# A change to a kernel

A Trainium2 kernel in raw Bass. Each change is traced through the code before it is run; then its result is given, and at the end why.

## The inputs

From the reference program:

~~~python
D_MODEL = 1024
BATCH = 1
SEQ = 512
DEPTH = 2
GRID_W = 64
CTX_LEN = 256
N_MIXERS = 2
NORM_EPS = 1e-6
MLA_HEADS = 8
QK_NOPE = 128
QK_ROPE = 64
V_DIM = 128
Q_LORA = 256
KV_LORA = 128
MLA_WIDTH = MLA_HEADS * V_DIM
MLA_IN_WIDTH = Q_LORA + KV_LORA + QK_ROPE + MLA_WIDTH
ROPE_AXIS_DIM = QK_ROPE // 2
ROPE_THETA = 10000.0
Q_BLOCK = 128
FOURIER_WIDTH = D_MODEL
FOURIER_GROUPS = 8
FOURIER_GROUP_DIM = FOURIER_WIDTH // FOURIER_GROUPS
N_MLA_LAYERS = (DEPTH + 1) // 2
N_FOURIER_LAYERS = DEPTH // 2
ADA_STD = 0.5 * D_MODEL ** -0.5
DEPTH_2 = 1
MOBA_HEADS = 8
MOBA_HEAD_DIM = 64
MOBA_BLOCK = 256
MOBA_TOPK = 3
MOBA_Q_CHUNK = 32
GLA_HEADS = 4
GLA_DK = D_MODEL // 2 // GLA_HEADS
GLA_DV = D_MODEL // GLA_HEADS
GLA_GATE_RANK = 16
GLA_GATE_TAU = 16.0
GLA_CHUNK = 64
T5_BUCKETS = 32
T5_MAX_DIST = 128
D_FF = 4 * D_MODEL
EPS = 1e-6
MOBA_WIDTH = MOBA_HEADS * MOBA_HEAD_DIM
GLA_K_WIDTH = GLA_HEADS * GLA_DK
GLA_V_WIDTH = GLA_HEADS * GLA_DV
D_IN = sum(IN_SPLIT_SIZES)
def setup_inputs(seed=0):
    out = dict(first_inputs(seed))
    for name, value in second_inputs(seed + 1).items():
        if name != "x":
            out[name + "_2"] = value
    return out
def setup_inputs(seed=0):
    import zlib
    import numpy as np
    out = dict(_drawn_inputs(seed))
    spreads = {}
    factors = {'ctx': 7.263,
     'norm_g': 8.0,
     'b_ada': 3.451,
     'mla_g_qa': 8.0,
     'mla_g_kva': 8.0,
     'moba_q_norm_g_2': 8.0,
     'moba_k_norm_g_2': 8.0,
     'gla_gate_bias_2': 4.037,
     'gla_out_norm_g_2': 3.493,
     't5_bias_2': 3.232}
    for name, (base, spread) in spreads.items():
        noise = np.random.default_rng([zlib.crc32(name.encode()), seed]).standard_normal(out[name].shape)
        drawn = base * np.exp(spread * noise) if base else spread * noise
        out[name] = jnp.asarray(drawn.astype(out[name].dtype))
    for name, factor in factors.items():
        out[name] = (out[name] * factor).astype(out[name].dtype)
    return out
~~~

## The kernel

This version passes the check below. Parts that the changes do not touch are left out, as marked.

~~~python
import math
from contextlib import ExitStack
import numpy as np
import concourse.bass as bass
from concourse import mybir
P = 128
T = 512
TC = 256
TK = T + TC
D = 1024
KC = D // P
TT = T // P
# ... lines 13 to 20 left out
GRID_W = 64
GROUP = 128
HALF = T // 2
MH = 8
MD = 64
BUCKETS = 32
MAX_DIST = 128
TOEP = T + P
# ... lines 29 to 35 left out
A0, G1, HD, MO, FG, FZ, FO, MV, MK, MS, BM, GK, GG, BG, WO, FF = (
# ... lines 37 to 40 left out
for _n, _r in VECS:
    ROW[_n] = sum(r for _, r in VECS[:len(ROW)])
NROWS = sum(r for _, r in VECS)
def shape_constants():
# ... lines 45 to 53 left out
    row = np.repeat(np.arange(T // GRID_W), GRID_W).astype(np.float32)
    col = np.tile(np.arange(GRID_W), T // GRID_W).astype(np.float32)
    cos, sin = [], []
    for pos in (row, col):
# ... lines 58 to 72 left out
    d = T - 1 - np.arange(TOEP)
    exact = BUCKETS // 2
    large = exact + (np.log(np.maximum(d, 1).astype(np.float32) / np.float32(exact))
                     / np.float32(math.log(MAX_DIST / exact)) * np.float32(BUCKETS - exact)).astype(np.int32)
    bucket = np.where(d < exact, np.maximum(d, 0), np.minimum(large, BUCKETS - 1))
    out["bucket_hot"] = ((np.arange(BUCKETS)[:, None] == bucket[None, :]) & (d >= 0)).astype(np.float32)
# ... lines 79 to 82 left out
        self.sem, self.base, self.k = sem, 0, 0
# ... lines 84 to 92 left out
def build(nc, d):
# ... lines 94 to 98 left out
    with ctx:
        KB = 1024
        BASE = 16512
        def at(name, kb, shape, dt=f32):
            return nc.alloc_sbuf_tensor_at(name, shape, dt, offset=BASE + int(kb * KB))
        def sem(name):
            return ctx.enter_context(nc.semaphore(name))
# ... lines 106 to 111 left out
        YH = at("y_hi", 88, [P, KC, T], f32r)
        YL = at("y_lo", 104, [P, KC, T], f32r)
        SG = at("gated", 120, [P, KC, T])
        MX = at("mixed", 136, [P, KC, T])
        IDENT = at("ident", 152, [P, P])
        WT, KS = at("token_sums", 152.5, [P, 8, 2]), at("mk_head_sums", 152.5625, [P, TT, MH])
        WM, RT, EW = at("token_mix", 152.6875, [P, TT]), at("token_rstd", 152.71875, [P, TT]), at("token_eps", 152.75, [P, TT])
        QR = at("mq_rstd", 152.8125, [P, 4, TT, 2])
        ONES = at("ones", 153, [P, P])
# ... lines 121 to 125 left out
        CACT = at("c_act", 154.5625, [P, KC, 2])
# ... lines 127 to 135 left out
        ACC = at("sq_sum", 158, [P, T])
        SQ = at("squares", 160, [P, 2, T])
        E = at("stage", 164, [P, 2, T])
# ... lines 139 to 153 stand in the diff
        HOT = at("bucket_hot_sb", 184, [BUCKETS, TOEP])
        MROW = at("mask_row_sb", 187, [P, TOEP])
        BROW = at("bias_row", 190, [P, TOEP])
        T5 = at("t5", 193, [BUCKETS, MH])
        T5R = at("t5_spread", 193.125, [BUCKETS, P])
# ... lines 159 to 184 left out
        def m_slot(q):
            return slice(P * (q * (q + 1) // 2), P * ((q + 1) * (q + 2) // 2))
        BIAS = at("toeplitz_bias", 120, [P, MH, T])
        VH, VL = at("mv_hi", 168, [P, TT, T], f32r), at("mv_lo", 176, [P, TT, T], f32r)
        KH, KL = at("mk_hi", 184, [P, 4, T], f32r), at("mk_lo", 192, [P, 4, T], f32r)
        QH = [at(f"mq_hi{n}", kb, [P, T], f32r) for n, kb in enumerate((156, 162, 148, 164))]
        QLO = [at(f"mq_lo{n}", kb, [P, T], f32r) for n, kb in enumerate((158, 205, 150, 166))]
# ... lines 192 to 206 left out
        SALL = at("states", 176, [P, TT - 1, DV])
# ... lines 208 to 219 left out
        BDEC = at("block_decay", 154.75, [P, 2, TT])
# ... lines 221 to 224 left out
        PB = ctx.enter_context(nc.psum_tensor("psum", [P, 8 * T], f32))
        def bank(b, n=T, o=0):
            return PB[:, b * T + o:b * T + o + n]
# ... lines 228 to 239 left out
        def f(ap):
            return ap.bitcast(f32)
        raw_full = [sem(f"raw_full{s}") for s in range(2)]
        hi_done = sem("w_hi_done")
# ... lines 244 to 250 stand in the diff
        s_t5 = sem("t5_loaded")
        s_adaw = [sem("ada_loaded0"), sem("ada_loaded1")]
        ones_set = sem("ones_set")
        cols_t = sem("cols_transposed")
        cols_done = sem("cols_done")
        cact_done = sem("c_act_done")
# ... lines 257 to 266 stand in the diff
        bias_mm = sem("bias_mm")
        bias_row = sem("bias_row_done")
# ... lines 269 to 281 left out
        norm = {k: sem(f"norm_{k}") for k in ("h", "sq", "acc", "ss", "sqrt", "rstd", "e", "hi", "lo")}
        HALVES = (slice(0, HALF), slice(HALF, T))
        N0 = 4 + 2 * 4
        def so_far(n, k):
            if n == 0:
                return 0
            first = {"acc": N0 + 2, "h": N0, "sq": N0, "ss": 2, "sqrt": 2, "rstd": 2}.get(k, 2 * KC)
            return first + {"acc": KC + 2, "ss": 1, "sqrt": 1, "rstd": 1}.get(k, KC) * (n - 1)
# ... lines 290 to 311 left out
        kd_d, kd_x, kd_e, kd_t = sem("kdec_exponent"), sem("kdec_exp"), sem("kdec_done"), sem("kdec_turned")
        kd_hi, kd_lo = sem("kdec_hi_done"), sem("kdec_lo_done")
# ... lines 314 to 320 stand in the diff
        toep = nc.dram_tensor("bias_scratch", (MH, P, TOEP), f32)
        FTMP = at("ff_scaled", 176, [P, 2, T])
# ... lines 323 to 327 left out
            return t0 + j if i is None else per * i + (t0 + j)
        def u_stage(c):
# ... lines 330 to 338 stand in the diff
            return AACC[(0, 1, 2, 0, 0, 2, 0, 1)[r]][:]
        def ada_source(r):
# ... lines 341 to 360 left out
        K_GAIN = slice(ROW["k_norm"], ROW["k_norm"] + 1)
# ... lines 362 to 369 left out
        @block.sync
        def _(sp):
# ... lines 372 to 383 stand in the diff
                    sp.wait_ge(lo_done, tile_no(t0 - 1, i, j, per))
                sp.dma_start(RAW[:, j % 2, :].rearrange("p (k n) -> p k n", k=k), src.rearrange("(k p) n -> p k n", p=P))\
# ... lines 386 to 403 left out
            load_tile(A0, None, 0, d["mla_w_in"][:, 0:P], KC)
            load_tile(A0, None, 1, d["mla_w_in"][:, P:2 * P], KC)
            sp.dma_start(CTOK[:], d["ctx"].rearrange("(m p) n -> p m n", p=P)).then_inc(s_ctx, 16)
            sp.dma_start(COS[:], d["rope_cos"]).then_inc(s_mask, 16)
            sp.dma_start(SIN[:], d["rope_sin"]).then_inc(s_mask, 16)
            sp.dma_start(HPICK[:], d["head_pick"]).then_inc(s_mask, 16)
# ... lines 410 to 416 stand in the diff
            sp.wait_ge(x_t, KC)
            gate_load(1)
            gate_tile(0)
            gate_tile(1)
            sp.wait_ge(bias_row, 2)
            sp.dma_start(toep.ap().rearrange("h (a b) t -> (h a) b t", b=MH), BROW[:].unsqueeze(1).to_broadcast([P, MH, TOEP]))\
                .then_inc(bias_out, 16)
            gate_tile(2)
            gate_tile(3)
# ... lines 426 to 432 stand in the diff
            def head_weights(h):
                sp.wait_ge(lo_done, HD + h - 1)
# ... lines 435 to 455 left out
            out_tile(6)
            out_tile(7)
# ... lines 458 to 464 stand in the diff
            load(FO, 2, d["fno_w_out"], 0)
            w = d["w_in_2"]
            mw, kw, vw = MH * MD, GH * DK, GH * DV
            sp.wait_ge(f_lo, KC)
            sp.wait_ge(bias_out, 16)
            sp.dma_start(BIAS[:], bass.AP(toep, P - 1, [[TOEP - 1, P], [P * TOEP, MH], [1, T]])).then_inc(s_bias, 16)
# ... lines 471 to 479 left out
            sp.wait_ge(o_lo, HEADS + MH)
# ... lines 481 to 494 left out
            def quarter(i):
                for b in range(8):
                    c = slice(D * 3 + P * b, D * 3 + P * (b + 1)) if i is None else bass.ds(D * i + P * b, P)
                    load_tile(FF + 48 * (i is None) + (b // 4) * 4, i, b % 4, d["w_up_2"][:, c], KC, 16)
                for b in range(8):
                    r = slice(D * 3, D * 4) if i is None else bass.ds(D * i, D)
# ... lines 501 to 505 left out
            for m in range(2 * TT):
                sp.wait_ge(out_c, m + 1)
                half = slice((m // TT) * T, (m // TT + 1) * T)
# ... lines 509 to 511 left out
        def _(pool):
# ... lines 513 to 515 left out
            def clear_sum(n):
                pool.memset(ACC[:, 0:T // 2], 0.0).then_inc(norm["acc"], 1)
                pool.memset(ACC[:, T // 2:T], 0.0).then_inc(norm["acc"], 1)
                pool.wait_ge(norm["acc"], so_far(n, "acc") + 2)
            def add_square(n, c, slot):
                pool.wait_ge(norm["sq"], so_far(n, "sq") + c + 1)
                pool.wait_ge(norm["acc"], so_far(n, "acc") + c + 2)
                pool.tensor_tensor(ACC[:], ACC[:], SQ[:, slot, :], ALU.add).then_inc(norm["acc"], 1)
            for j in range(4):
                split_lo(A0, None, j)
# ... lines 526 to 538 left out
            def add_half_square(n, cols):
                pool.wait_ge(norm["sq"], n + 1)
                pool.wait_ge(norm["acc"], n + 2)
                pool.tensor_tensor(ACC[:, cols], ACC[:, cols], SQ[:, n % 2, cols], ALU.add).then_inc(norm["acc"], 1)
# ... lines 543 to 559 left out
            pool.wait_ge(ada_mm, ADA0 + 8)
            clear_sum(1)
            pool.memset(ACC2[:], 0.0).then_inc(s2_acc, 1)
            with pool.Fori(0, 2) as i:
                for j in range(4):
# ... lines 565 to 567 left out
                    pool.tensor_tensor(ACC2[:], ACC2[:], E[:, j % 2, :], ALU.add).then_inc(s2_acc, 1)
# ... lines 569 to 605 left out
        def _(act):
            def split_hi(t0, i, j, per=4):
                act.wait_ge(raw_full[j % 2], raw_count(t0, i, j, per))
                act.activation(WH[:, j, :], RAW[:, j % 2, :], ACT.Copy).then_inc(hi_done, 1)
# ... lines 610 to 616 left out
            act.wait_ge(ones_set, 2)
            act.activation(DUMMY[:, 0:1], EPST[:], ACT.Silu)
            def x_copy(c):
                act.wait_ge(x_t, c + 1)
                act.activation(HT[:, c, :], bank(c % 6), ACT.Copy).then_inc(x_copied, 1)
            for c in range(4):
                x_copy(c)
# ... lines 624 to 632 stand in the diff
                act.activation(JUNK[:], XTOK[:, m, :], ACT.Square, accum_out=RSC[:, m:m + 1]).then_inc(row_ss, 1)
            act.wait_ge(row_ss, TT)
            act.wait_ge(ones_set, 3)
# ... lines 636 to 652 stand in the diff
                act.activation(JUNK[:], CTOK[:, m, :], ACT.Square, accum_out=RSC[:, TT + m:TT + m + 1]).then_inc(row_ss, 1)
            act.wait_ge(row_ss, 7)
# ... lines 655 to 664 stand in the diff
                act.wait_ge(u0_e, KC + c + 1)
                act.activation(UCH[:, c, :], E[:, c % 2, 0:TC], ACT.Copy).then_inc(u0_hi, 1)
            for j in range(4):
# ... lines 668 to 671 left out
                elif j == 2:
# ... lines 673 to 679 left out
                split_hi(G1, None, j)
# ... lines 681 to 683 left out
            act.activation(RKV[:, 0:TC], bank(4, TC, TC), ACT.Sqrt, scale=1.0 / KVL, bias=EPST[:])
            act.activation(RKV[:, TC:TK], bank(6), ACT.Sqrt, scale=1.0 / KVL, bias=EPST[:]).then_inc(a_sqrt, 1)
            def head_hi(h):
# ... lines 687 to 693 stand in the diff
                if r < 4:
                    split_hi(G1 + 4, None, r)
                else:
# ... lines 697 to 701 left out
                elif r == 3:
                    act.wait_ge(a_n, 2)
                    act.activation(CQH[:], CQ[:], ACT.Copy).then_inc(a_hi, 1)
                elif r == 4:
                    act.wait_ge(a_n, 3)
                    act.activation(CKH[:], CK[:], ACT.Copy).then_inc(a_hi, 1)
            def unit(j, u):
                par, out = j % 2, unit_out(j, u)
                if u == ROPED:
                    act.wait_ge(un_e, j // 2 + 1)
                    rows = slice(ROPE * par, ROPE * (par + 1))
# ... lines 713 to 717 left out
                elif u == NOPED:
                    act.activation(QNH[:, par, :], out, ACT.Copy).then_inc(un_hi, 1)
                elif u == K_LAT:
                    act.activation(KNH[par][:, TC:TK], out, ACT.Copy).then_inc(un_hi, 1)
                elif u == K_CTX:
# ... lines 723 to 749 left out
            for j in range(HEADS):
# ... lines 751 to 777 left out
                elif j >= 5:
                    split_hi(MO, None, j - 5)
            unit(LAST, O_LAT)
            output(LAST)
            split_hi(MO, None, 3)
            act.activation(DUMMY[:, 0:1], EPST[:], ACT.Sqrt)
            def half_square(n, c, cols):
                act.wait_ge(norm["h"], n + 1)
                act.wait_ge(norm["acc"], n + 1)
# ... lines 787 to 797 left out
            for j in range(4):
                half_square(j, j, slice(0, T))
                split_hi(MO + 4, None, j)
# ... lines 801 to 804 left out
            split_hi(FG, None, 0)
            for j, chunks in ((1, (0, 1, 2)), (2, (3, 4, 5)), (3, (6, 7))):
# ... lines 807 to 809 left out
                split_hi(FG, None, j)
# ... lines 811 to 816 left out
            for j in range(4):
# ... lines 818 to 820 left out
                split_hi(FG + 4, None, j)
# ... lines 822 to 853 left out
            with act.Fori(0, 2) as i:
                for j in range(4):
                    c = 4 * i + j
                    act.wait_ge(norm["h"], so_far(1, "h") + c + 1)
                    act.wait_ge(norm["acc"], so_far(1, "acc") + c + 1)
# ... lines 859 to 981 left out
            with act.Fori(0, 2) as i:
# ... lines 983 to 986 left out
                def decays(hh):
# ... lines 988 to 991 left out
                    act.activation(DEC[:, hh, :].unsqueeze(2), BT[:, n, :].rearrange("p (n c) -> p n c", c=CH)[:, :, CH - 1:CH],
# ... lines 993 to 1004 left out
                def values(hh):
# ... lines 1006 to 1011 left out
                    for j in range(2 * hh, 2 * hh + 2):
                        split_hi(GK + 8, i, j, 12)
# ... lines 1014 to 1034 left out
                def out_gate(j):
                    act.wait_ge(tile_done, tile_no(GK + 9, i, j, 12))
                    act.activation(SG[:, 4 * i + j, :], bank(gate_out_bank(j)), ACT.Silu).then_inc(y_s, 1)
                    split_hi(GK + 12, i, j, 12)
# ... lines 1039 to 1062 left out
            for c in range(KC):
                act.wait_ge(on_done, 3 + c + 1)
                act.activation(YH[:, c, :], SG[:, c, :], ACT.Copy).then_inc(y_hi, 1)
            with act.Fori(0, 2) as i:
                for j in range(4):
                    act.wait_ge(tile_done, tile_no(GG + 1, i, j))
                    act.activation(GSIG[:, 4 * i + j, :], bank(4 + j), ACT.Sigmoid).then_inc(gg_s, 1)
                    split_hi(GG + 4, i, j)
            with act.Fori(0, 2) as i:
                for j in range(4):
                    c = 4 * i + j
                    act.wait_ge(tile_done, tile_no(BG + 1, i, j))
                    split_hi(BG + 4, i, j)
                    act.wait_ge(x_e, c + 1)
                    act.activation(UH[:, c, :], E[:, j % 2, :], ACT.Copy).then_inc(x_hi, 1)
            with act.Fori(0, 2) as i:
                for j in range(4):
                    c = 4 * i + j
                    act.wait_ge(norm["h"], so_far(2, "h") + c + 1)
                    act.wait_ge(norm["acc"], so_far(2, "acc") + c + 1)
# ... lines 1083 to 1085 left out
                    split_hi(WO + 4, i, j)
            root(2, 4)
            def quarter(i):
                t0 = FF + 48 * (i is None)
                at8 = lambda k: 24 + k if i is None else 8 * i + k
                for b in range(8):
# ... lines 1092 to 1096 left out
                    split_hi(t0 + (b // 4) * 4 + 4, i, j, 16)
# ... lines 1098 to 1100 left out
                for b in range(8 if i is not None else 4):
                    j = b % 4
                    act.wait_ge(tile_done, tile_no(t0 + 8 + (b // 4) * 4 + 1, i, j, 16))
                    split_hi(t0 + (b // 4) * 4 + 12, i, j, 16)
# ... lines 1105 to 1111 left out
        def _(v):
            steps = Steps(link_s)
            def link(ins):
                ins.then_inc(link_s, 1)
                steps.k += 1
                v.wait_ge(link_s, steps.now())
# ... lines 1118 to 1149 stand in the diff
            def first_modulation(half):
                chunks = slice(4 * half, 4 * half + 4)
# ... lines 1152 to 1154 left out
                v.tensor_tensor(two(ADAL[0][:, 0:16]), part[:, :, :, 0], bias, ALU.add)
                link(v.tensor_tensor(two(ADAC[:]), part[:, :, :, 1], bias, ALU.add))
                scales, weights = slice(KC + 4 * half, KC + 4 * half + 4), COLS[:, g0 + 4 * half:g0 + 4 * half + 4]
                v.scalar_tensor_tensor(MULL[0][:, chunks], ADAL[0][:, scales], 1.0, weights, ALU.add, ALU.mult)
                v.scalar_tensor_tensor(MULC[:, chunks], ADAC[:, scales], 1.0, weights, ALU.add, ALU.mult).then_inc(mod_done, 1)
                v.wait_ge(mod_done, half + 1)
            def lat_e(c):
                if c >= 3:
                    v.wait_ge(u0_lo, c - 2)
                v.scalar_tensor_tensor(u_stage(c), HT[:, c, :], MULL[0][:, c:c + 1], bank(3), ALU.mult, ALU.mult).then_inc(u0_e, 1)
            def lat_lo(c):
                v.wait_ge(u0_hi, c + 1)
                v.scalar_tensor_tensor(UL[:, c, :], u_stage(c), ADAL[0][:, c:c + 1], f(UH[:, c, :]), ALU.add, ALU.subtract).then_inc(u0_lo, 1)
            for half in range(2):
                v.wait_ge(ada_mm, ADA0 if half else 3)
                if half == 0:
                    v.wait_ge(rs_mm, 1)
                    v.wait_ge(x_copied, KC)
# ... lines 1173 to 1181 left out
            def ctx_e(c):
# ... lines 1183 to 1185 left out
                v.tensor_scalar(E[:, c % 2, 0:TC], turned_ctx(c), MULC[:, c:c + 1], ADAC[:, c:c + 1], ALU.mult, ALU.add).then_inc(u0_e, 1)
# ... lines 1187 to 1196 left out
            def rotate(out, src, tmp):
                v.tensor_tensor(out, src, COS[:], ALU.mult)
                link(v.stream_shuffle(tmp, src, swap))
                link(v.tensor_tensor(tmp, tmp, SIN[:], ALU.mult))
                return v.tensor_tensor(out, out, tmp, ALU.add)
            link(v.tensor_scalar(QGAIN[:], COLS[:, ROW["q_norm"]:ROW["q_norm"] + 1], MD ** -0.5, None, ALU.mult))
            link(v.tensor_scalar(COLS[:, ROW["g_qa"]:ROW["g_qa"] + 2], COLS[:, ROW["g_qa"]:ROW["g_qa"] + 2], MLA_SCALE, None, ALU.mult))
            def modulation(r, k0=0, k1=KC):
                if k0 == 0:
# ... lines 1206 to 1212 stand in the diff
                    into = acc if k == KC - 1 else part
                    if k:
                        ins = v.scalar_tensor_tensor(into, w[:, k, :], CACT[:, k, 0:1], part, ALU.mult, ALU.add)
                    else:
                        ins = v.tensor_scalar(into, w[:, k, :], CACT[:, k, 0:1], None, ALU.mult)
                    if k < KC - 1:
                        link(ins)
                    else:
                        ins.then_inc(ada_used, 1)
# ... lines 1222 to 1229 left out
            link(v.reciprocal(RQ[:], RQ[:]))
# ... lines 1231 to 1234 left out
            link(v.reciprocal(RKV[:], RKV[:]))
            v.scalar_tensor_tensor(CK[:], CK[:], COLS[:, gk:gk + 1], RKV[:], ALU.mult, ALU.mult).then_inc(a_n, 1)
            modulation(3)
            for n, (lo, hi, src) in enumerate(((KPL, KPH, KP), (CQL, CQH, CQ), (CKL, CKH, CK))):
                v.wait_ge(a_hi, n + 1)
                v.tensor_tensor(lo[:], src[:], f(hi[:]), ALU.subtract).then_inc(a_lo, 1)
            def unit(j, u):
# ... lines 1242 to 1245 left out
                elif u == NOPED:
                    v.tensor_tensor(QNL[:, par, :], out, f(QNH[:, par, :]), ALU.subtract).then_inc(un_lo, 1)
                elif u == ROPED:
                    hi, lo = slice(ROPE * par, ROPE * (par + 1)), slice(ROPE * (1 - par), ROPE * (2 - par))
                    v.tensor_tensor(QPS[lo, par, :], QPF[hi, :], f(QPS[hi, par, :]), ALU.subtract).then_inc(un_lo, 1)
                elif u == K_LAT:
                    v.tensor_tensor(KNL[par][:, TC:TK], out, f(KNH[par][:, TC:TK]), ALU.subtract).then_inc(un_lo, 1)
                elif u == K_CTX:
# ... lines 1254 to 1256 left out
            def scale(j, q):
                n, par = 4 * j + q, q % 2
                v.wait_ge(s_exp, n + 1)
                link(v.reciprocal(PSUM_[:, 2 + par:3 + par], PSUM_[:, par:par + 1]))
# ... lines 1261 to 1285 left out
            v.wait_ge(ada_mm, ADA0 + 4)
            mod = bank(5, 64).rearrange("p (c n) -> p c n", n=2)
            v.tensor_tensor(ADAL[0][:, 16:24], mod[:, 0:8, 0], COLS[:, b0 + 16:b0 + 24], ALU.add)
            link(v.tensor_tensor(ADAL[1][:, 0:8], mod[:, 8:16, 0], COLS[:, b0 + 24:b0 + 32], ALU.add))
# ... lines 1290 to 1338 left out
            def attention_added(c, out, cols):
                v.scalar_tensor_tensor(HT[:, c, cols], out, ADAL[0][:, 16 + c:17 + c], HT[:, c, cols], ALU.mult, ALU.add).then_inc(norm["h"], 1)
# ... lines 1341 to 1349 left out
            def half_lo(h, c):
                n = KC * h + c
                v.wait_ge(norm["hi"], n + 1)
                v.scalar_tensor_tensor(UL[:, c, HALVES[h]], norm_stage(h, c), ADAL[1][:, c:c + 1], f(UH[:, c, HALVES[h]]),
                                       ALU.add, ALU.subtract).then_inc(norm["lo"], 1)
# ... lines 1355 to 1362 left out
            for c in range(4, KC):
                v.wait_ge(mo_half, c - 3)
                attention_added(c, bank(c - 4, HALF), HALVES[0])
                if c == 6:
                    v.wait_ge(ada_mm, ADA0 + 6)
# ... lines 1368 to 1393 left out
            v.wait_ge(ada_mm, ADA0 + 8)
# ... lines 1395 to 1443 left out
            v.tensor_scalar(EW[:], WM[:], EPS / D, EPS ** 3, ALU.mult, ALU.add).then_inc(s2_mix, 1)
# ... lines 1445 to 1449 left out
            v.scalar_tensor_tensor(RS[:], RS[:], EPS, bank(2), ALU.mult, ALU.add).then_inc(s2_mix, 1)
# ... lines 1451 to 1472 left out
            def key_normed(m):
# ... lines 1474 to 1476 left out
                v.tensor_tensor(KT[:, m, :].rearrange(heads, d=MD), bank(m).rearrange(heads, d=MD),
                                KS[:, m, :].unsqueeze(2).to_broadcast([P, MH, MD]), ALU.mult).then_inc(k_n, 1)
# ... lines 1479 to 1557 left out
            for h in range(GH):
                v.wait_ge(l_up, h + 1)
                v.tensor_scalar(MN[:, h, :], bank(h), COLS[:, gb + h:gb + h + 1], 0.0, ALU.add, ALU.min).then_inc(l_min, 1)
# ... lines 1561 to 1563 left out
            for h in range(GH):
                v.tensor_tensor_scan(BT[:, h, :], RST[:], MN[:, h, :], 0.0, ALU.mult, ALU.add).then_inc(b_done, 1)
            v.wait_ge(s_mask, 96)
            with v.Fori(0, 2) as i:
                steps.loop(i, 2 * 7)
                def operands(hh):
# ... lines 1570 to 1574 left out
                    v.tensor_tensor(QS[:, :, 2, :], QS[:, :, 1, :], ends[:, :, 0:1].to_broadcast([P, TT, CH]), ALU.mult).then_inc(g_e, 1)
# ... lines 1576 to 1586 left out
                    link(v.tensor_tensor(KST[hh][:, :, 0:3:2, :], two(GQK[:, 2 + hh, :]), two(KX[:]), ALU.mult))
                    v.tensor_tensor(KST[hh][:, :, 1, :], KST[hh][:, :, 0, :], ends[:, :, 1:2].to_broadcast([P, TT, CH]), ALU.mult).then_inc(kd_e, 1)
                    v.wait_ge(g_hi, 6 * i + (3 * hh + 3))
                    v.tensor_tensor(KFL[hh][:], KST[hh][:, :, 0, :], f(KFH[hh][:]), ALU.subtract).then_inc(g_lo, 1)
                def values_lo(hh):
                    for m in range(TT):
                        v.wait_ge(gv_hi, 8 * i + (4 * hh + m + 1))
                        vals = slice(hh * DV, (hh + 1) * DV)
                        v.tensor_tensor(GVL[:, m, vals], bank(4 + m, DV, DV * hh), f(GVH[:, m, vals]), ALU.subtract).then_inc(gv_lo, 1)
                def masked(hh):
# ... lines 1597 to 1600 left out
                    v.copy_predicated(AMF[:].rearrange("p (k n) -> p k n", n=P),
                                      CMASK[:].unsqueeze(1).to_broadcast([P, TT, P]),
# ... lines 1603 to 1609 left out
                def states(hh):
# ... lines 1611 to 1613 left out
                    ins = v.tensor_copy(SALL[:, 0, :], kv_bank(hh, 0))
                    for c in range(1, TT - 1):
                        link(ins)
                        ins = v.scalar_tensor_tensor(SALL[:, c, :], SALL[:, c - 1, :], BDEC[:, hh, c:c + 1], kv_bank(hh, c), ALU.mult, ALU.add)
                    ins.then_inc(st_f, 1)
# ... lines 1619 to 1621 left out
                def normed(hh):
                    v.wait_ge(go_rt, 2 * i + hh + 1)
                    link(v.reciprocal(E[:, hh, :], E[:, hh, :]))
                    v.wait_ge(y_s, 4 * i + 4)
                    og = ROW["out_norm"]
                    for x in range(2):
                        gate = SG[:, 4 * i + 2 * hh + x, :]
                        link(v.tensor_tensor(gate, gate, E[:, hh, :], ALU.mult))
# ... lines 1630 to 1649 left out
            for c in range(KC):
                v.wait_ge(y_hi, c + 1)
                v.tensor_tensor(YL[:, c, :], SG[:, c, :], f(YH[:, c, :]), ALU.subtract).then_inc(y_lo, 1)
            with v.Fori(0, 2) as i:
                steps.loop(i, 4)
                for j in range(4):
# ... lines 1656 to 1658 left out
                    link(v.tensor_tensor(E[:, j % 2, :], bank(j), GSIG[:, c, :], ALU.mult))
                    v.tensor_tensor(E[:, j % 2, :], E[:, j % 2, :], MX[:, c, :], ALU.add).then_inc(x_e, 1)
# ... lines 1661 to 1663 left out
            with v.Fori(0, 2) as i:
                for j in range(4):
                    c = 4 * i + j
                    v.wait_ge(tile_done, tile_no(WO + 1, i, j))
                    v.tensor_tensor(HT[:, c, :], bank(j), HT[:, c, :], ALU.add).then_inc(norm["h"], 1)
# ... lines 1669 to 1672 left out
            link(v.tensor_tensor(RS[:], RS[:], RS[:], ALU.mult))
            def quarter(i):
                t0 = FF + 48 * (i is None)
                at8 = lambda k: 24 + k if i is None else 8 * i + k
                for b in range(8):
                    v.wait_ge(f_r, at8(b + 1))
                    link(v.tensor_tensor(SQ[:, b % 2, :], E[:, b % 2, :], E[:, b % 2, :], ALU.mult))
                    v.wait_ge(f_sq, at8(b + 1))
                    v.tensor_tensor(UL[:, b, :], SQ[:, b % 2, :], f(UH[:, b, :]), ALU.subtract).then_inc(f_ylo, 1)
                for b in range(8):
                    v.wait_ge(tile_done, tile_no(t0 + 8 + (b // 4) * 4 + 1, i, b % 4, 16))
                    link(v.tensor_tensor(FTMP[:, b % 2, :], bank(b % 4), RS[:], ALU.mult))
                    v.tensor_tensor(HT[:, b, :], FTMP[:, b % 2, :], HT[:, b, :], ALU.add).then_inc(f_h, 1)
# ... lines 1686 to 1693 left out
        def _(pe):
# ... lines 1695 to 1710 left out
                        product(tile_no(t0, i, j), j, xh, xl, ready=ready if j == 0 else None, before=before)
            pe.wait_ge(ones_set, 1)
# ... lines 1713 to 1768 stand in the diff
                if c >= 2:
                    pe.wait_ge(u0_e, KC + c - 1)
                for m in range(TC // P):
                    mm = pe.transpose(turned_ctx(c)[:, m * P:(m + 1) * P], CTOK[:, m, c * P:(c + 1) * P], IDENT[:])
# ... lines 1773 to 1776 left out
            pe.wait_ge(bias_row, 2)
            for k in range(KC):
# ... lines 1779 to 1783 left out
                if k == 0:
                    pe.wait_ge(mod_done, 1)
# ... lines 1786 to 1792 left out
            for j in range(2, 4):
# ... lines 1794 to 1797 left out
                if j == 2:
                    for n in range(2):
                        pe.wait_ge(a_sq, n + 1)
                        pe.matmul(bank(6), ONES[:], SQ[:, n, :], start=n == 0, stop=n == 1).then_inc(a_ss, 1)
            pe.wait_ge(a_sq, 3)
            pe.matmul(bank(4, TC, TC), ONES[:], SQ[:, 1, 0:TC], start=True, stop=True).then_inc(a_ss, 1)
            def lat_key_sums():
                pe.wait_ge(a_sq, 4)
# ... lines 1806 to 1812 stand in the diff
            for r in range(7):
                if r < 2:
# ... lines 1815 to 1822 left out
            def unit(j, u):
                if u == TURNED:
                    pe.wait_ge(lo_done, HD + 4)
                    for k in range(TK // P):
                        mm = pe.transpose(unit_out(j, u)[:, k * P:(k + 1) * P], CK[:, k * P:(k + 1) * P], IDENT[:])
# ... lines 1828 to 1832 left out
                elif u == K_CTX and j:
                    pe.wait_ge(un_lo, unit_no(j, NOPED))
                elif u == K_LAT and j >= 2:
# ... lines 1836 to 1842 left out
                elif u == K_LAT:
# ... lines 1844 to 1847 left out
            def scores(j, q):
# ... lines 1849 to 1853 left out
                s = slice(q * P, (q + 1) * P)
                for b, (k0, k1) in enumerate(((0, T), (T, TK))):
# ... lines 1856 to 1860 left out
            def turn(j, q):
# ... lines 1862 to 1864 left out
                for k in range(TK // P):
                    mm = pe.transpose(bank(2, P, k * P), PA[:, q % 2, k * P:(k + 1) * P], IDENT[:])
                mm.then_inc(t_mm, 1)
            def weigh(j, q0=0, q1=4):
# ... lines 1869 to 1871 left out
                s = slice(q0 * P, q1 * P)
# ... lines 1873 to 1876 left out
            def output(j):
                pe.wait_ge(un_lo, unit_no(j, O_LAT) if j >= LAST - 1 else unit_no(j + 2, K_LAT))
                s = slice(512 + P, 512 + 2 * P)
# ... lines 1880 to 1927 left out
            def half_sums(h):
                pe.wait_ge(norm["acc"], 2 + 4 + 4 * (h + 1))
                pe.matmul(bank(3, HALF), ONES[:], ACC[:, HALVES[h]], start=True, stop=True).then_inc(norm["ss"], 1)
# ... lines 1931 to 1949 left out
            def sums(n, b):
                pe.wait_ge(norm["acc"], so_far(n, "acc") + KC + 2)
                pe.matmul(bank(b), ONES[:], ACC[:], start=True, stop=True).then_inc(norm["ss"], 1)
# ... lines 1953 to 2017 left out
            pe.wait_ge(norm["acc"], so_far(1, "acc") + KC + 2)
# ... lines 2019 to 2024 left out
            pe.matmul(bank(2), ONES[:], ACC2[:], start=True, stop=True).then_inc(s2_ss, 1)
# ... lines 2026 to 2124 left out
            pe.wait_ge(o_lo, HEADS + MH)
# ... lines 2126 to 2140 left out
            with pe.Fori(0, 2) as i:
# ... lines 2142 to 2157 left out
                def kv(hh):
                    pe.wait_ge(kd_lo, 2 * i + (hh + 1))
                    if hh:
                        pe.wait_ge(y_s, 4 * i + 2)
# ... lines 2162 to 2231 left out
                pe.wait_ge(y_s, 4 * i + 4)
# ... lines 2233 to 2296 left out
~~~

## The check

Each version is built for the chip and then run in the instruction-level simulator with its race detector on. The run must end, and the outputs must be finite and agree with the reference within bounds. A version can fail by a data race, a semaphore race, a deadlock, NaN or inf, wrong values, a read of memory that it has not written, or a refusal by the build. The simulator fills memory that was never written with NaN and refuses most reads of bytes that still belong to an earlier tile.

## Change 1, to the kernel above

~~~diff
--- before.py
+++ after.py
@@ -139,15 +139,16 @@
         UCH = at("uc_hi", 88, [P, KC, TC], f32r)
         UCL = at("uc_lo", 96, [P, KC, TC], f32r)
         DIAG = at("rstd_diag", 160, [P, TT, P])
-        SEL = at("two_columns", 155.875, [P, 2, 2])
         AROW = [at(f"ada_row{n}", 164 - 2 * n, [2, T]) for n in range(2)]
-        AROW.append(at("ada_row2", 166, [2, T]))
+        AROW += [at("ada_row2", 166, [4, T]), at("ada_row3", 204, [2, T])]
         XTOK = at("x_tok", 104, [P, TT, D])
         AD = [at("ada_w0", 120, [P, KC, T]), at("ada_w1", 136, [P, KC, T])]
         AB = [at("ada_back0", 104, [P, KC, T]), at("ada_back1", 88, [P, KC, T])]
         AL4 = at("ada_late", 168, [P, KC, T])
         AQ = [AD[0], AD[1], at("ada_w2", 32, [P, KC, T]), AB[1]]
         AACC = [at("ada_sum0", 156, [P, T]), at("ada_sum1", 158, [P, T]), at("ada_sum2", 204, [P, T])]
+        QHI, QLOW = at("ada_second_hi", 120, [P, KC, T], f32r), at("ada_second_lo", 136, [P, KC, T], f32r)
+        CSPLIT, SEL4 = at("c_act_split", 155.875, [P, KC, 4], f32r), at("row_pairs", 154.625, [4, 2])
         VROWS = at("vec_rows", 168, [NROWS, P])
         JUNK = at("junk", 170, [P, D])
         CTOK = at("ctx_tok", 174, [P, TC // P, D])
@@ -244,7 +245,8 @@
         lo_done = sem("w_lo_done")
         tile_done = sem("tile_done")
         s_vec = sem("vec_loaded")
-        s_x = sem("x_loaded")
+        s_x = [sem("x_loaded0"), sem("x_loaded1")]
+        s_first = sem("ada_first_second_half_loaded")
         s_ctx = sem("ctx_loaded")
         s_const = sem("const_loaded")
         mo_half = sem("attention_out_first_half")
@@ -257,10 +259,10 @@
         ada_mm = sem("ada_multiplied")
         s_adaq, ada_used = [s_adaw[0], s_adaw[1], sem("ada_loaded2"), sem("ada_loaded3")], sem("ada_used")
         x_t = sem("x_transposed")
-        x_copied = sem("x_copied")
+        x_copied = sem("x_copied_then_quarter_hi")
         row_ss = sem("row_sums")
         x_scaled = sem("ctx_scaled")
-        diag_done, rs_mm, mod_done = sem("rstd_diag_done"), sem("rstd_spread"), sem("mod0_done")
+        diag_done, rs_mm, mod_done = sem("rstd_diag_then_quarter_lo"), sem("rstd_spread"), sem("mod0_done")
         ada_row = sem("ada_rows_copied")
         xn_t = sem("xn_transposed")
         u0_e, u0_hi, u0_lo = sem("u0_e"), sem("u0_hi"), sem("u0_lo")
@@ -314,7 +316,7 @@
         at_mm, am_f, am_hi, am_lo = sem("attn_mm"), sem("attn_masked"), sem("attn_hi_done"), sem("attn_lo_done")
         kv_mm, st_f, st_hi, st_lo = sem("kv_mm"), sem("states_done"), sem("states_hi_done"), sem("states_lo_done")
         go_mm, go_sq, go_ss, go_rt, on_done = sem("gla_o_mm"), sem("gla_o_sq"), sem("gla_o_sums"), sem("gla_o_sqrt"), sem("gla_o_normed")
-        g_si, y_s, y_e, y_hi, y_lo = sem("g_out_silu"), sem("g_out_copied"), sem("g_out_gated"), sem("gy_hi_done"), sem("gy_lo_done")
+        y_s, y_hi, y_lo = sem("g_out_copied"), sem("gy_hi_done"), sem("gy_lo_done")
         gg_s = sem("gate_gla")
         x_e, x_hi, x_lo = sem("mixed_e"), sem("mixed_hi"), sem("mixed_lo")
         f_r, f_sq, f_ylo, f_h = sem("relu_done"), sem("relu_sq_hi"), sem("relu_sq_lo"), sem("ff_added")
@@ -330,9 +332,9 @@
             return bank(4 + c % 3)
         def turned_ctx(c):
             return bank(6 + c % 2, TC)
-        ADA0 = 5
+        ADA0 = 6
         def ada_row_bank(q):
-            return bank(2 if q == 3 else 6)
+            return bank(6 if q in (0, 3) else 2)
         def ada_columns(q):
             return bank(7, 8, 8 * q)
         def ada_sum(r):
@@ -372,12 +374,15 @@
             def ada_weights(q):
                 return d["w_ada"][q // 6, :, (q % 6) * T:(q % 6 + 1) * T].rearrange("(k p) n -> p k n", p=P)
             sp.dma_start(IDENT[:], d["identity"]).then_inc(s_const, 16)
-            sp.dma_start(XTOK[:], d["x"].rearrange("(m p) n -> p m n", p=P)).then_inc(s_x, 16)
-            sp.dma_start(AQ[0][:], ada_weights(0)).then_inc(s_adaq[0], 16)
+            for n in range(2):
+                sp.dma_start(XTOK[:, 2 * n:2 * n + 2, :], d["x"][2 * P * n:2 * P * (n + 1), :].rearrange("(m p) n -> p m n", p=P)).then_inc(s_x[n], 16)
+            for n, loaded in enumerate((s_adaq[0], s_first)):
+                sp.dma_start(AQ[0][:, 4 * n:4 * n + 4, :], ada_weights(0)[:, 4 * n:4 * n + 4, :]).then_inc(loaded, 16)
+            sp.dma_start(AQ[2][:], ada_weights(2)).then_inc(s_adaq[2], 16)
             sp.dma_start(T5[:], d["t5_bias_2"]).then_inc(s_t5, 16)
             sp.dma_start(HOT[:], d["bucket_hot"]).then_inc(s_t5, 16)
             sp.dma_start(MROW[:], d["mask_row"]).then_inc(s_t5, 16)
-            for q in range(1, 4):
+            for q in (1, 3):
                 sp.dma_start(AQ[q][:], ada_weights(q)).then_inc(s_adaq[q], 16)
             def load_tile(t0, i, j, src, k, per=4):
                 if t0 or j >= 2:
@@ -410,7 +415,7 @@
             def gate_load(r):
                 sp.dma_start(ada_source(r)[:], ada_weights(4 + r)).then_inc(s_adaw[r % 2], 16)
             load_tile(A0, None, 2, d["mla_w_in"][:, 2 * P:3 * P], KC)
-            sp.wait_ge(ada_mm, 1)
+            sp.wait_ge(ada_mm, 4)
             gate_load(0)
             key_rope_tile()
             sp.wait_ge(row_ss, TT + 1)
@@ -426,7 +431,7 @@
             sp.wait_ge(tile_done, 4)
             gate_load(2)
             gate_tile(4)
-            sp.wait_ge(ada_used, 3)
+            sp.wait_ge(ada_used, 2)
             gate_load(3)
             for r in range(5, 8):
                 gate_tile(r)
@@ -458,7 +463,7 @@
             sp.dma_start(CDR[:], d["dft_dim"]).then_inc(s_dft, 16)
             for m in range(4):
                 sp.dma_start(DFR[:, 2 * m:2 * m + 2, :], d["dft_tok"][m].rearrange("(k p) n -> p k n", p=P)).then_inc(s_dft, 16)
-            sp.wait_ge(ada_used, 7)
+            sp.wait_ge(ada_used, 6)
             gate_load(7)
             load(FG, 2, d["fno_w_in"], D)
             load(FZ, 2, d["fno_w_in"], 0)
@@ -624,9 +629,12 @@
             act.wait_ge(cols_done, 1)
             for n in range(2):
                 act.activation(CACT[:, :, n], COLS[:, 8 * n:8 * n + 8], ACT.Silu).then_inc(cact_done, 1)
+            act.wait_ge(cact_done, 2)
+            act.activation(CSPLIT[:, :, 0:2], CACT[:], ACT.Copy).then_inc(cact_done, 1)
             for c in range(4, KC):
                 x_copy(c)
-            act.wait_ge(s_x, 16)
+            act.wait_ge(s_x[0], 16)
+            act.wait_ge(s_x[1], 16)
             for m in range(TT):
                 if m >= 1:
                     act.wait_ge(row_ss, m)
@@ -636,17 +644,21 @@
             act.activation(RSC[:, 0:TT], RSC[:, 0:TT], ACT.Sqrt, scale=1.0 / D, bias=EPST[:]).then_inc(row_ss, 1)
             def ada_row_copy(n, q, done):
                 act.wait_ge(ada_mm, done)
-                act.activation(AROW[n][:], ada_row_bank(q)[0:2, :], ACT.Copy).then_inc(ada_row, 1)
+                act.activation(AROW[n][:], ada_row_bank(q)[0:4 if q == 1 else 2, :], ACT.Copy).then_inc(ada_row, 1)
             ada_row_copy(0, 0, 1)
             ada_row_copy(1, 2, 2)
-            split_hi(A0, None, 0)
-            split_hi(A0, None, 1)
+            act.wait_ge(s_adaq[1], 16)
+            for n in range(4):
+                act.activation(QHI[:, 2 * n:2 * n + 2, :], AQ[1][:, 2 * n:2 * n + 2, :], ACT.Copy).then_inc(x_copied, 1)
             def lat_hi(c):
                 act.wait_ge(u0_e, c + 1)
                 act.activation(UH[:, c, :], u_stage(c), ACT.Identity, bias=ADAL[0][:, c:c + 1]).then_inc(u0_hi, 1)
             for c in range(4):
                 lat_hi(c)
-            ada_row_copy(2, 3, 4)
+            ada_row_copy(2, 1, 4)
+            split_hi(A0, None, 0)
+            split_hi(A0, None, 1)
+            ada_row_copy(3, 3, 5)
             act.wait_ge(s_ctx, 16)
             for m in range(TC // P):
                 act.wait_ge(row_ss, TT + 1 + m)
@@ -655,10 +667,10 @@
             act.activation(RSC[:, TT:6], RSC[:, TT:6], ACT.Sqrt, scale=1.0 / D, bias=EPST[:]).then_inc(row_ss, 1)
             for c in range(4, KC):
                 lat_hi(c)
+            split_hi(A0, None, 2)
             act.wait_ge(row_ss, 9)
             for m in range(TC // P):
                 act.activation(CTOK[:, m, :], CTOK[:, m, :], ACT.Copy, scale=RSC[:, TT + m:TT + m + 1]).then_inc(x_scaled, 1)
-            split_hi(A0, None, 2)
             act.wait_ge(kv_raw[1], 16)
             split_hi(A0, None, 3)
             for c in range(KC):
@@ -687,7 +699,7 @@
                 act.wait_ge(kv_raw[h % 2], 16 * (h // 2 + 2) if h % 2 else 32 * (h // 2 + 1))
                 act.wait_ge(raw_full[h % 2], raw_count(HD, None, h))
                 act.activation(WH[:, h % 4, 0:768], RAW[:, h % 2, 0:768], ACT.Copy).then_inc(hi_done, 1)
-            act.wait_ge(ada_used, 2)
+            act.wait_ge(ada_used, 1)
             for r in range(7):
                 act.wait_ge(tile_done, G1 + r + 1)
                 act.activation(SG[:, r, :], bank(r % 4), ACT.Silu)
@@ -1118,32 +1130,24 @@
             v.memset(ONES[:], 1.0).then_inc(ones_set, 1)
             v.memset(EPST[:], EPS).then_inc(ones_set, 1)
             v.memset(RSC[:], 0.0).then_inc(ones_set, 1)
-            link(v.memset(SEL[:], 1.0))
-            link(v.memset(SEL[:, 0, 1:2], 0.0))
-            v.memset(SEL[:, 1, 0:1], 0.0).then_inc(ones_set, 1)
             v.wait_ge(cols_t, 1)
             v.tensor_copy(COLS[:, 0:NROWS], bank(7, NROWS)).then_inc(cols_done, 1)
             v.wait_ge(cols_done, 1)
-            v.wait_ge(s_t5, 48)
-            v.tensor_copy(T5R[:].rearrange("b (h a) -> b h a", h=MH), T5[:].unsqueeze(2).to_broadcast([BUCKETS, MH, P // MH]))\
-                .then_inc(bias_row, 1)
-            def weigh_quarter(n):
-                acc, w = AACC[n][:], AQ[1]
-                link(v.tensor_scalar(acc, w[:, 0, :], CACT[:, 0, n:n + 1], None, ALU.mult))
-                for k in range(1, KC):
-                    ins = v.scalar_tensor_tensor(acc, w[:, k, :], CACT[:, k, n:n + 1], acc, ALU.mult, ALU.add)
-                    if k < KC - 1:
-                        link(ins)
-                return ins
-            v.wait_ge(s_adaq[1], 16)
-            v.wait_ge(cact_done, 2)
-            weigh_quarter(0)
             v.wait_ge(row_ss, TT + 1)
             link(v.reciprocal(RSC[:, 0:TT], RSC[:, 0:TT]))
             v.wait_ge(s_const, 16)
             for m in range(TT):
                 v.tensor_scalar(DIAG[:, m, :], IDENT[:], RSC[:, m:m + 1], None, ALU.mult).then_inc(diag_done, 1)
-            weigh_quarter(1).then_inc(ada_used, 1)
+            link(v.tensor_tensor(SEL4[:], IDENT[0:4, 0:2], IDENT[0:4, 2:4], ALU.add))
+            v.wait_ge(cact_done, 3)
+            v.tensor_tensor(CSPLIT[:, :, 2:4], CACT[:], f(CSPLIT[:, :, 0:2]), ALU.subtract).then_inc(cact_done, 1)
+            v.wait_ge(s_t5, 48)
+            v.tensor_copy(T5R[:].rearrange("b (h a) -> b h a", h=MH), T5[:].unsqueeze(2).to_broadcast([BUCKETS, MH, P // MH]))\
+                .then_inc(bias_row, 1)
+            for n in range(4):
+                v.wait_ge(x_copied, KC + n + 1)
+                k = slice(2 * n, 2 * n + 2)
+                v.tensor_tensor(QLOW[:, k, :], AQ[1][:, k, :], f(QHI[:, k, :]), ALU.subtract).then_inc(diag_done, 1)
             v.wait_ge(bias_mm, 1)
             v.tensor_tensor(BROW[:], PB[:, 0:TOEP], MROW[:], ALU.add).then_inc(bias_row, 1)
             b0, g0 = ROW["b_ada"], ROW["norm_g"]
@@ -1206,7 +1210,8 @@
                     v.wait_ge(s_adaw[r % 2], 16 * (1 + r // 2 + 1))
                     if r == 3:
                         v.wait_ge(ada_mm, ADA0 + 1)
-                    v.wait_ge(ada_used, r + 1)
+                    if r:
+                        v.wait_ge(ada_used, r)
                 acc, w = ada_sum(r), ada_source(r)
                 part = acc if r >= 6 else bank(7 if r else 5)
                 for k in range(k0, k1):
@@ -1713,56 +1718,70 @@
             for _ in range(18):
                 pe.matmul(bank(6, P), ONES[:], ONES[:], start=True, stop=True)
             pe.wait_ge(s_const, 16)
-            pe.wait_ge(s_x, 16)
-            def turn_x(c):
+            def turn_x(c, m0, m1):
                 if c >= 6:
                     pe.wait_ge(x_copied, c - 5)
-                for m in range(TT):
+                for m in range(m0, m1):
                     mm = pe.transpose(bank(c % 6, P, m * P), XTOK[:, m, c * P:(c + 1) * P], IDENT[:])
-                mm.then_inc(x_t, 1)
-            for c in range(5):
-                turn_x(c)
+                if m1 == TT:
+                    mm.then_inc(x_t, 1)
+            pe.wait_ge(s_x[0], 16)
+            for c in range(6):
+                turn_x(c, 0, 2)
+            pe.wait_ge(s_x[1], 16)
+            for c in range(4):
+                turn_x(c, 2, TT)
             pe.wait_ge(s_vec, 16 * (len(VECS) + 2))
             pe.transpose(bank(7, NROWS), VROWS[:], IDENT[0:NROWS, 0:NROWS]).then_inc(cols_t, 1)
-            for c in range(5, KC):
-                turn_x(c)
+            for c in range(4, 6):
+                turn_x(c, 2, TT)
+            for c in range(6, KC):
+                turn_x(c, 0, TT)
             def ada(q, k0=0, k1=KC):
                 if k0 == 0:
                     pe.wait_ge(s_adaq[q], 16)
                 for k in range(k0, k1):
+                    if q == 0 and k == 4:
+                        pe.wait_ge(s_first, 16)
                     mm = pe.matmul(ada_row_bank(q)[0:2, :], CACT[:, k, :], AQ[q][:, k, :], start=k == 0, stop=k == KC - 1)
                 if k1 == KC:
                     mm.then_inc(ada_mm, 1)
             def turn_row(n, q):
                 pe.wait_ge(ada_row, n + 1)
                 for b in range(4):
-                    mm = pe.transpose(ada_columns(q)[:, 2 * b:2 * b + 2], AROW[n][:, b * P:(b + 1) * P], IDENT[0:2, 0:2])
+                    out, row = ada_columns(q)[:, 2 * b:2 * b + 2], AROW[n][:, b * P:(b + 1) * P]
+                    if q == 1:
+                        mm = pe.matmul(out, row, SEL4[:], start=True, stop=True)
+                    else:
+                        mm = pe.transpose(out, row, IDENT[0:2, 0:2])
                 return mm
             pe.wait_ge(cact_done, 2)
+            pe.wait_ge(x_copied, KC)
             ada(0)
-            pe.wait_ge(bias_row, 1)
             pe.wait_ge(x_copied, KC)
-            pe.matmul(bank(0), T5R[:], HOT[:, 0:T], start=True, stop=True)
-            pe.matmul(bank(1, P), T5R[:], HOT[:, T:TOEP], start=True, stop=True).then_inc(bias_mm, 1)
-            turn_row(0, 0)
-            for _ in range(8):
-                pe.matmul(bank(3, P), ONES[:], ONES[:], start=True, stop=True)
             ada(2)
             pe.wait_ge(diag_done, TT)
             for m in range(TT):
                 mm = pe.matmul(bank(3, P, m * P), ONES[:], DIAG[:, m, :], start=True, stop=True)
             mm.then_inc(rs_mm, 1)
+            turn_row(0, 0)
+            pe.wait_ge(bias_row, 1)
+            pe.matmul(bank(0), T5R[:], HOT[:, 0:T], start=True, stop=True)
+            pe.matmul(bank(1, P), T5R[:], HOT[:, T:TOEP], start=True, stop=True).then_inc(bias_mm, 1)
+            turn_row(1, 2).then_inc(ada_mm, 1)
+            pe.wait_ge(cact_done, 4)
+            for k in range(KC):
+                pe.wait_ge(x_copied, KC + k // 2 + 1)
+                pe.matmul(ada_row_bank(1)[0:4, :], CSPLIT[:, k, :], QHI[:, k, :], start=k == 0, stop=False)
+            for k in range(KC):
+                pe.wait_ge(diag_done, TT + k // 2 + 1)
+                mm = pe.matmul(ada_row_bank(1)[0:2, :], CSPLIT[:, k, 0:2], QLOW[:, k, :], start=False, stop=k == KC - 1)
+            mm.then_inc(ada_mm, 1)
             ada(3, 0, 1)
-            turn_row(1, 2).then_inc(ada_mm, 1)
+            turn_row(2, 1)
             ada(3, 1, KC)
             def last_columns():
-                turn_row(2, 3)
-                pe.wait_ge(ones_set, 4)
-                pe.wait_ge(ada_used, 1)
-                for b in range(4):
-                    for n in range(2):
-                        mm = pe.matmul(ada_columns(1)[:, 2 * b:2 * b + 2], AACC[n][:, b * P:(b + 1) * P], SEL[:, n, :], start=n == 0, stop=n == 1)
-                mm.then_inc(ada_mm, 1)
+                turn_row(3, 3).then_inc(ada_mm, 1)
             def turn_ctx(c):
                 if c == 0:
                     pe.wait_ge(x_scaled, 2)
@@ -1806,7 +1825,7 @@
                 pe.wait_ge(a_sqrt, 1)
                 pe.matmul(bank(6), ONES[:], SQ[:, 0, :], start=True, stop=True).then_inc(a_ss, 1)
             def modulation(r):
-                pe.wait_ge(ada_used, r + 2)
+                pe.wait_ge(ada_used, r + 1)
                 for b in range(4):
                     mm = pe.matmul(bank(5, 2, 2 * (4 * r + b)), ada_sum(r)[:, b * P:(b + 1) * P], ONES[:, 0:2], start=True, stop=True)
                 mm.then_inc(ada_mm, 1)
~~~

### Trace

1. Hunks in the diff's order.
- Buffers: `SEL` goes. `AROW[2]` becomes [4, T] at 166 and `AROW[3]` is new at 204. `QHI` is at 120, `QLOW` at 136, `CSPLIT` at 155.875 and `SEL4` at 154.625.
- Semaphores: `s_x` becomes a pair and `s_first` is new. `x_copied` and `diag_done` gain later increments. `g_si` and `y_e` go.
- `ADA0` goes from 5 to 6. `ada_row_bank` gives bank 6 for q = 0 and 3, bank 2 for q = 1 and 2.
- sync: x and `AQ[0]` load in halves, `AQ[2]` loads earlier, `gate_load(0)` waits `ada_mm` 4, and `ada_used` waits drop by one.
- ACT: copies into `CSPLIT` and `QHI`, four row copies, and the `split_hi` calls move.
- DVE: `weigh_quarter` goes; `SEL4`, the low half of `CSPLIT` and `QLOW` come.
- PE: x turns in halves, quarter 1 becomes split matmuls, and the order changes. `modulation` waits drop by one.

2. Bytes. `CSPLIT` is 8·4·4 = 128 bytes, so 155.875 to 156 KB, ending where `AACC[0]` starts. `CACT` is 64 bytes from 154.5625, ending at 154.625 where `SEL4` takes 8 bytes; `BDEC` starts at 154.75. Some neighbouring allocations are left out. `AROW[3]` shares 204 with `AACC[2]`. It is read by `turn_row(3, 3)`, whose increment is `ada_mm` 6, and the vector queue waits `ADA0` before its later `modulation` writes. That reuse is ordered.

3. Does `QHI` overwrite weights still in use? It lies on `AQ[0]`. ACT runs `ada_row_copy(0, 0, 1)` first, which waits `ada_mm` 1, the end of `ada(0)`. `QLOW` lies exactly on `AQ[1]`; each two-chunk subtraction waits `x_copied` 9, 10, 11, 12, so ACT's reads are over, and the in-place fp32 subtraction goes element on element. `gate_load(0)` waits `ada_mm` 4, after every quarter 1 matmul. Clean.

4. Counts of `ada_mm`: `ada(0)` gives 1, `ada(2)` 2, `turn_row(1, 2)` 3, the split quarter 4, `ada(3, 1, KC)` 5, `last_columns` 6. ACT's copies wait 1, 2, 4, 5. The first vector half waits 3 and the second 6. These agree. `cact_done` goes 1, 2, 3 on ACT, then 4 on DVE after a wait for 3, so the increments are ordered. `diag_done` is 4 then 8, all from one queue. `ada_used` now starts at `modulation(0)`, and each shown wait falls by one.

5. x turns: chunks 0 to 5 take m = 0, 1 after `s_x[0]`, and the rest after `s_x[1]`. `x_t` increments only at `m1 == TT`, in order 0 to 7. Chunks 6 and 7 reuse banks 0 and 1 after `x_copied` 1 and 2. ACT waits both x loads before its squares. `ada(0)` waits `s_adaq[0]` and, at k = 4, `s_first`. These hold.

6. Quarter 1 arithmetic. The first eight matmuls write rows 0 to 3 of bank 2 with `CSPLIT` (high pair, low pair) by `QHI`; eight more add the high pair by `QLOW` to rows 0 to 1. By the Trainium skill's PSUM page, the bits set by the first group make the later matmuls add. `SEL4` rows are (1,0), (0,1), (1,0), (0,1), so `turn_row(2, 1)` sums rows 0+2 and 1+3. Bank 2 was free: `turn_row(1, 2)` waits `ada_row` 2, the copy of quarter 2.

7. Now bank 6 for quarter 3. Who else uses it? Line 329 is `def u_stage(c):` and the next line is `return bank(4 + c % 3)`. So `u_stage(2)` is bank 6 in full, [128, 512]. `lat_e(2)` writes it on DVE, `lat_hi(2)` reads it on ACT and `lat_lo(2)` reads it on DVE. The old `ada_row_bank` put q = 3 in bank 2, outside banks 4 to 6; the new one puts it at `bank(6 ...)[0:2, :]`.

8. When does each side run? In half 0 DVE waits `ada_mm` 3, `rs_mm` 1 and `x_copied` 8, then runs the modulation and the lat chunks 0 to 3; ACT's `for c in range(4): lat_hi(c)` confirms that chunk 2 is among them. Lines 1173 to 1181 are left out, but `lat_e` itself waits only `u0_lo`, from c = 3. PE, after `turn_row(1, 2)` raises `ada_mm` to 3, waits `cact_done` 4, `x_copied` 9 to 12 and `diag_done` 5 to 8, then runs `ada(3, 0, 1)`, which waits only `s_adaq[3]`. That is one matmul with `start=True` into bank 6, rows 0 to 1, all 512 columns.

9. Can anything order the pair? For `lat_e(2)` first, PE would need a wait that proves it, such as one on `u0_e`, `u0_hi`, `u0_lo` or `ada_row` 3, before `ada(3, 0, 1)`; the printed sequence has none, and the `ada_row` 3 wait sits in `turn_row(2, 1)`, one call later. `diag_done` 8 is raised by `QLOW`, before the lat work on DVE. For the matmul first, DVE would need an increment issued after it; the next one on PE is `ada_mm` 5, behind `turn_row(2, 1)`. That needs `ada_row_copy(2, 1, 4)`, which ACT issues after `lat_hi(3)`, so a DVE wait there would be circular. No left-out vector line can order it that way.

10. Effect. Matmul k = 0 of quarter 3 and the chunk 2 stage overlap in the same bytes. The PSUM page calls two engines on one bank and quadrant at once a collision, and it must be guarded by a semaphore. Values break too: if `lat_e(2)` lands second, it replaces the k = 0 partial sum and k = 1 to 7 add onto staged latents; if first, rows 0 and 1 of the stage are overwritten before `lat_lo(2)`.

11. `ada(3, 1, KC)` comes after `lat_hi(3)` through `ada_row` 3. `lat_hi(3)` needs `u0_e` 4, whose `lat_e(3)` waits `u0_lo` 1 only, so from the shown lines `lat_lo(2)` need not be done either. This is a second unordered pair on bank 6.

12. Deadlock check of the rest. PE's bias matmuls need `bias_row` 1, which DVE raises before `QLOW`; DVE's `bias_mm` wait follows `QLOW`, whose `x_copied` needs only `ada_mm` 2. `split_hi(A0)` now runs after `ada_mm` 4, and sync's third tile and `gate_load(0)` come behind it without feeding quarter 1. No cycle appears.

13. Weighing: the bank 6 overlap is unordered on every schedule, and the race detector would meet it before outputs are compared. Wrong values rank second. The forecast is a data race on bank 6 between `ada(3, 0, 1)` and the `u_stage(2)` accesses.

Verdict before the run: it fails with a data race (chance of passing: 6 in 100).

### Result

The version failed with a data race.

~~~text
PsumBankConflict: PSUM bank conflict (core 0): DVE WRITE(psum) and the earlier PE WRITE(psum) both use PSUM bank 6, partitions 0-31, and nothing orders them: the earlier instruction is PE instruction #98 and engine DVE is only synchronized with PE instructions through #81.
Prior Instruction I-5736 :  PE Matmult wait:S[ada_loaded3]>=16 out=[dt.float32@psum_set+3072:[[4096, 2], [1, 512]]] in=[dt.float32@ada_back1_98_set:[[4096, 128], [1, 512]], dt.float32@c_act_74_set:[[16, 128], [1, 2]]] start_tensor_calc=True stop_tensor_calc=False tile_size=(128, 32) tile_position=(0, 0) 
Current Instruction I-3437 : DVE TensorScalarPtr out=[dt.float32@psum_set+3072:[[4096, 128], [1, 512]]] in=[dt.float32@residual_49_set+1024:[[4096, 128], [1, 512]], dt.float32@mul_lat0_71_set+2:[[8, 128], [1, 1]], dt.float32@psum_set+1536:[[4096, 128], [1, 512]]] op0=AluOpType.mult reverse0=False op1=AluOpType.mult reverse1=False apply_transpose=False is_tensor_scalar_addr=False is_scalar_tensor_tensor=True is_tensor_tensor_scan=False negate_second_output=False  update:S[u0_e]++1
~~~

## Trying a fix

Steps 7 to 11 found it: instruction #98 is `ada(3, 0, 1)`, I-3437 is `lat_e(2)`, and DVE knows PE only through #81. Quarter 3 must leave bank 6; sharing bank 2 requires starting after `turn_row(2, 1)` confirms quarter 1's copy.

~~~diff
--- before.py
+++ after.py
@@ -335,5 +335,5 @@
         ADA0 = 6
         def ada_row_bank(q):
-            return bank(6 if q in (0, 3) else 2)
+            return bank(2 if q else 6)
         def ada_columns(q):
             return bank(7, 8, 8 * q)
@@ -1778,7 +1778,6 @@
                 mm = pe.matmul(ada_row_bank(1)[0:2, :], CSPLIT[:, k, 0:2], QLOW[:, k, :], start=False, stop=k == KC - 1)
             mm.then_inc(ada_mm, 1)
-            ada(3, 0, 1)
             turn_row(2, 1)
-            ada(3, 1, KC)
+            ada(3)
             def last_columns():
                 turn_row(3, 3).then_inc(ada_mm, 1)
~~~

Quarter 3 returns to bank 2 and begins after `ada_row` 3, so neither quarter 1's copy nor the latent stages in banks 4 to 6 meet it. `ada_mm` still counts to 6. The wait depends on `lat_hi(3)`, whose inputs need only earlier PE work, so no cycle appears. `turn_row(3, 3)` waits for the last copy before later bank use. Remaining risks are left-out reuse and faults hidden behind the first. Chance of passing: 84 in 100.

The patched version passed the check.

The run confirms that bank 2, entered after the `ada_row` 3 wait, closes the conflict, and that nothing behind it fails the check; the patched version was not run on a chip. It cures the fault. "Quarter 3 must leave bank 6" is too strong: holding it there until `lat_lo(2)` has read would also order the pair, provided that the left-out lines run `lat_lo(2)` before the vector queue's wait for `ada_mm` 6; that was not run. Given up is the k = 0 matmul ahead of `turn_row(2, 1)`. Neither hunk was tested alone.

## Why change 1 failed

The deciding rule, that two engines on one PSUM bank and quadrant need an order, is in the message's "nothing orders them" and in the Trainium skill's PSUM page. Before the change quarter 3 was in bank 2, and the bank 6 quarters, `ada(0)` and `ada(2)`, preceded the `rs_mm` increment that the vector queue awaits. Results on a chip could be wrong too: accesses in one window collide, and either write can destroy the other's data (not run).

The trace in hindsight. The forecast was right, by the true cause. One step is overstated. Step 10 says of a first `lat_e(2)` that the rows "are overwritten before `lat_lo(2)`"; that holds only if the matmul, which waits on `s_adaq[3]`, lands that early.

Step 8 leaned on left-out lines 1173 to 1181; the result settles that no wait there orders the pair. Step 11's second pair rests on the unseen order of `lat_lo(2)` and `lat_e(3)`, and no message names it. The patched version lacks it: quarter 3 is in bank 2. Step 12's absence of a deadlock stayed untested in the failing version, since the conflict came first; the patched version, with `ada(3)` moved, ran to the end.

To carry over. When a change reassigns which PSUM bank a function returns for some index, list every other access to that bank and find, for each pair on different engines that shares a 32-partition quadrant, the semaphore waits that order it.
